# A change to a kernel

A Trainium2 kernel in Tile for eight cores. Each change is traced through the code before it is run; then its result is given, and at the end why.

## The inputs

From the reference program:

~~~python
D_MODEL = 1024
BATCH = 1
SEQ = 1024
DEPTH = 1
DEC_BATCH = 1
DEC_SEQ = 512
PAST_LEN = 128
ATTN_WIDTH = D_MODEL // 2
CONV_WIDTH = D_MODEL - ATTN_WIDTH
HEAD_DIM = 64
N_HEADS = ATTN_WIDTH // HEAD_DIM
N_KV_HEADS = 2
KV_GROUP = N_HEADS // N_KV_HEADS
KV_WIDTH = N_KV_HEADS * HEAD_DIM
IN_WIDTH = ATTN_WIDTH + 2 * KV_WIDTH + 2 * CONV_WIDTH
CONV_K = 31
GRID_W = 64
ROPE_THETA = 10000.0
AXIS_DIM = HEAD_DIM // 2
Q_BLOCK = 128
N_EXPERTS = 16
EXPERT_FF = 2 * D_MODEL
CAPACITY_FACTOR = 2
EPS = 1e-6
kernel_name = "hymba_attn_conformer_ec_moe_encoder"
_drawn_inputs = setup_float32
def setup_float32(seed: int = 0) -> dict:
    key = jax.random.key(0)
    ks = jax.random.split(key, 20)
    f32 = jnp.float32
    def nrm(k, shape, scale):
        return jax.random.normal(k, shape, f32) * scale
    def gain(k, shape):
        return 1.0 + 0.02 * jax.random.normal(k, shape, f32)
    return {
        "x_prompt": nrm(ks[0], (BATCH, SEQ, D_MODEL), 1.0),
        "x_sample": nrm(ks[1], (DEC_BATCH, DEC_SEQ, D_MODEL), 1.0),
        "attn_norm_g": gain(ks[2], (DEPTH, D_MODEL)),
        "w_in": nrm(ks[3], (DEPTH, D_MODEL, IN_WIDTH), D_MODEL ** -0.5),
        "q_norm_g": gain(ks[4], (DEPTH, HEAD_DIM)),
        "k_norm_g": gain(ks[5], (DEPTH, HEAD_DIM)),
        "conv_dw_w": nrm(ks[6], (DEPTH, CONV_K, CONV_WIDTH), CONV_K ** -0.5),
        "conv_dw_b": nrm(ks[7], (DEPTH, CONV_WIDTH), 0.02),
        "conv_ln_g": gain(ks[8], (DEPTH, CONV_WIDTH)),
        "conv_ln_b": nrm(ks[9], (DEPTH, CONV_WIDTH), 0.02),
        "attn_out_g": gain(ks[10], (DEPTH, ATTN_WIDTH)),
        "conv_out_g": gain(ks[11], (DEPTH, CONV_WIDTH)),
        "w_out": nrm(ks[12], (DEPTH, D_MODEL, D_MODEL), D_MODEL ** -0.5),
        "ffn_norm_g": gain(ks[13], (DEPTH, D_MODEL)),
        "w_router": nrm(ks[14], (DEPTH, D_MODEL, N_EXPERTS), D_MODEL ** -0.5),
        "w_gate": nrm(ks[15], (DEPTH, N_EXPERTS, D_MODEL, EXPERT_FF), D_MODEL ** -0.5),
        "w_up": nrm(ks[16], (DEPTH, N_EXPERTS, D_MODEL, EXPERT_FF), D_MODEL ** -0.5),
        "w_down": nrm(ks[17], (DEPTH, N_EXPERTS, EXPERT_FF, D_MODEL), EXPERT_FF ** -0.5),
    }
def setup_float32(seed=0):
    import zlib
    import numpy as np
    out = dict(_drawn_inputs(seed))
    spreads = {}
    factors = {'q_norm_g': 4.269,
     'k_norm_g': 3.853,
     'conv_ln_g': 4.043,
     'conv_ln_b': 4.695,
     'attn_out_g': 4.389,
     'conv_out_g': 4.23,
     'ffn_norm_g': 4.272}
    for name, (base, spread) in spreads.items():
        noise = np.random.default_rng([zlib.crc32(name.encode()), seed]).standard_normal(out[name].shape)
        drawn = base * np.exp(spread * noise) if base else spread * noise
        out[name] = __import__('jax').numpy.asarray(drawn.astype(out[name].dtype))
    for name, factor in factors.items():
        out[name] = (out[name] * factor).astype(out[name].dtype)
    return out
def setup_inputs():
    return {k: jnp.asarray(v).astype(jnp.bfloat16) for k, v in setup_float32(0).items()}
~~~

## The kernel

This version passes the check below. Parts that the changes do not touch are left out, as marked.

~~~python
import contextlib
import numpy as np
import concourse.bass as bass
import concourse.tile as tile
from concourse import mybir
F32 = mybir.dt.float32
BF = mybir.dt.bfloat16
FP = mybir.dt.float16
ACT = mybir.ActivationFunctionType
ALU = mybir.AluOpType
AX = mybir.AxisListType
ET = mybir.EngineType
GRP = [list(range(8))]
EPS = 1e-6
# ... lines 15 to 35 left out
def _tables():
# ... lines 37 to 48 left out
    pc = np.zeros((8, 128, 8 + 256), np.float32)
# ... lines 50 to 66 left out
    return c16, c32, pc, np.arange(1024, dtype=np.float16)[None]
def kernel(tc, ins, outs):
    nc = tc.nc
    pe, dve, act, pool, sp = nc.tensor, nc.vector, nc.scalar, nc.gpsimd, nc.sync
    pid = sp.partition_id()
    xp, xs = ins["x_prompt"][0], ins["x_sample"][0]
# ... lines 73 to 77 left out
    with contextlib.ExitStack() as st:
        RG = st.enter_context(tc.tile_pool(name="RG", bufs=1))
        cst = st.enter_context(tc.tile_pool(name="cst", bufs=1))
# ... lines 81 to 83 left out
        dr = st.enter_context(tc.tile_pool(name="dr", bufs=1, space=bass.MemoryType.DRAM))
        st.enter_context(tc.manual_schedule(engines={ET.PE, ET.SP}))
        def R(shape, dt, name, kb):
            return RG.tile(shape, dt, name=name, offset=int(kb * KB))
        def T2(shape, dt, name):
            return f2.tile(shape, dt, name=name, tag="f2")
        def PS(shape, dt, name):
            return ps.tile(shape, dt, name=name, tag="b")
        def S(shape, name, dt=F32):
            n = int(np.prod(shape[1:])) * mybir.dt.size(dt)
            tag = 32 if n <= 32 else 64 if n <= 64 else 1024 if n > 512 else 512
            return sm.tile(shape, dt, name=name, tag=f"s{tag}", bufs=(24 if tag == 32 else 4))
# ... lines 96 to 107 left out
        sp.dma_start(out=x0[:], in_=xp[bass.ds(pid * 128, 128), :])
# ... lines 109 to 111 left out
        sp.dma_start(out=xt1[0:16, :], in_=xp[bass.ds((pid * 128 + 1008) % 1024, 16), :])
        sp.dma_start(out=xt1[16:32, :], in_=xp[bass.ds((pid * 128 + 128) % 1024, 16), :])
        sp.dma_start(out=xt1[32:48, :], in_=xs[bass.ds((pid * 64 + 496) % 512, 16), :])
        sp.dma_start(out=xt1[48:112, :], in_=xs[bass.ds(pid * 64, 64), :])
        sp.dma_start(out=xt1[112:128, :], in_=xs[bass.ds((pid * 64 + 64) % 512, 16), :])
        wkv = R([128, 8, 256], BF, "wkv", 24)
        sp.dma_start(out=wkv[:], in_=win[:, :, 512:768])
        pcs = cst.tile([128, 264], F32, name="pcs")
        sp.dma_start(out=pcs[:], in_=pc_t[bass.ds(pid, 1), :, :].rearrange("a p c -> (a p) c"))
        dwr = R([32, 512], BF, "dwr", 148)
        pool.memset(dwr[:], 0.0)
        act.dma_start(out=dwr[0:31, :], in_=ins["conv_dw_w"][0])
        qkg = cst.tile([128, 2, 64], BF, name="qkg")
        act.dma_start(out=qkg[:, 0, :], in_=ins["q_norm_g"][0, :].partition_broadcast(128))
# ... lines 126 to 134 stand in the diff
            if h == 0:
                sp.dma_start(out=wq[:], in_=win[:, :, 0:512])
        sp.dma_start(out=xS2[0:64, :], in_=xs[bass.ds(pid * 64, 64), :])
        sp.dma_start(out=xS2[64:128, :], in_=xs[bass.ds(pid * 64, 64), :])
        dwb = cst.tile([128, 4], BF, name="dwb")
        act.dma_start(out=dwb[:], in_=ins["conv_dw_b"][0, :].rearrange("(c p) -> p c", p=128), allow_slow_non_contiguous=True)
        gb = R([128, 4, 512], BF, "gb", 154)
        for i, nm in enumerate(("attn_out_g", "conv_out_g", "conv_ln_g", "conv_ln_b")):
            act.dma_start(out=gb[:, i, :], in_=ins[nm][0, :].partition_broadcast(128))
        gff = R([128, 1024], BF, "gff", 158)
        act.dma_start(out=gff[:], in_=ins["ffn_norm_g"][0, :].partition_broadcast(128))
        wr = cst.tile([128, 8, 16], BF, name="wr")
        act.dma_start(out=wr[:], in_=ins["w_router"][0].rearrange("(k p) e -> p k e", p=128))
        wo = R([128, 8, 1024], BF, "wo", 124)
        sp.dma_start(out=wo[:], in_=ins["w_out"][0].rearrange("(k p) c -> p k c", p=128))
        ident, iota, i32, sel = c16[:, 0:128], c16[:, 128:256], c16[:, 256:288], c16[0:32, 288:320]
        tokid = c16[:, 320:328]
        identf, tri, pair, onesf = c32[:, 0:128], c32[:, 128:256], c32[:, 256:384], c32[:, 384:512]
# ... lines 153 to 160 left out
        def load_chunk(e, i):
            kind, c = ORDER[i]
            t = R([128, 4096], BF, f"w{kind}{e}{c}", 8 * i)
            if kind == "d":
                v = t[:].rearrange("p (k c) -> p k c", k=16)
                src = ins["w_down"][0, e].rearrange("(k p) c -> p k c", p=128)[:, :, c * 256:(c + 1) * 256]
            else:
                v = t[:].rearrange("p (k c) -> p k c", k=8)
                w = ins["w_gate"] if kind == "g" else ins["w_up"]
# ... lines 170 to 177 stand in the diff
                pe.matmul(pdw[32 * j:32 * j + 32, g, :], lhsT=dwr[:, 32 * g:32 * g + 32], rhs=sel[:, 8 * j:8 * j + 8],
                          start=True, stop=True)
        Wd = R([128, 8, 16, 32], FP, "Wd", 68)
        dwp = cst.tile([128, 16, 8], F32, name="dwp")
        act.copy(dwp[:], pdw[:])
        xT = R([128, 8, 2, 256], FP, "xT", 140)
# ... lines 184 to 189 left out
        for ti, (xt, pf, xh, eng) in enumerate(((x0, pf0, xh0, dve), (xt1, pf1, xh1, pool))):
# ... lines 191 to 228 left out
        def rope(src, rows, nh, j, s, out, rs):
            T = rows.stop - rows.start
# ... lines 231 to 245 left out
        KA, KB_, VA, qA, qB = [None] * 2, [None] * 2, [None] * 2, [None] * 2, [None] * 2
        AT = 76
        KA[0] = R([128, 2, 8, 128], FP, "KA0", AT)
        KA[1] = R([128, 2, 8, 64], FP, "KA1", AT + 4)
        KB_[0] = R([68, 2, 8, 128], FP, "KB0", AT + 6)
        KB_[1] = R([68, 2, 8, 64], FP, "KB1", AT + 10)
        VA[0] = R([128, 8, 2, 129], FP, "VA0", AT + 12)
        VA[1] = R([128, 4, 2, 129], FP, "VA1", AT + 16.25)
        qA[0] = R([128, 8, 128], FP, "qA0", AT + 18.5)
        qB[0] = R([68, 8, 128], FP, "qB0", AT + 20.5)
        qA[1] = cst.tile([128, 2, 4, 64], FP, name="qA1")
        qB[1] = R([68, 2, 4, 64], FP, "qB1", AT + 22.5)
        pool.memset(KB_[0][64:68], -1.0)
        pool.memset(KB_[1][64:68], -1.0)
        pkP = PS([128, 256], F32, "pk")
        n = 0
        for hl in range(2):
# ... lines 263 to 276 stand in the diff
        pR = PS([128, 256], F32, "pR")
        for ti in range(2):
            D = S([128, 128], "D")
            dve.tensor_scalar(D[:], identf, xn_rs[:, 0:1] if ti == 0 else rsm[:], None, op0=ALU.mult)
            pe.matmul(pR[:, ti * 128:(ti + 1) * 128], lhsT=onesf, rhs=D[:], start=True, stop=True)
        dve.tensor_copy(Rb[:, 16:144], pR[:, 0:128])
        dve.tensor_copy(Rb[:, 144:256], pR[:, 144:256])
        dve.tensor_copy(Rb[:, 0:16], pR[:, 128:144])
        def k_side(s, src_k, src_v, vrows, T, rsi):
            kss = S([128, 2], "kss")
            for h in range(2):
                j2 = S([128, 64], "j2")
                act.activation(j2[0:T], src_k[:, h * 64:(h + 1) * 64], ACT.Square, accum_out=kss[0:T, h:h + 1])
            krs = S([128, 2], "krs")
            rsq(krs[0:T], kss[0:T], 1.0 / 64, eq[0:T, 1, rsi:rsi + 1], 2)
            kf = S([128, 2, 64], "kf")
            rope(src_k, slice(0, T), 2, 1, s, kf[0:T], krs[0:T])
            kh = S([128, 2, 2, 64], "kh", FP)
            kl = S([128, 2, 64], "kl", FP)
            dve.tensor_copy(kh[0:T], kf[0:T].unsqueeze(2).to_broadcast([T, 2, 2, 64]))
            dve.tensor_tensor(kl[0:T], kf[0:T], kh[0:T, :, 0, :], op=ALU.subtract)
            vf = S([128, 2, 64], "vf")
            act.activation(vf[vrows], src_v, ACT.Copy, scale=xn_rs[vrows, rsi:rsi + 1])
            vs = cst.tile([128, 2, 129], FP, name=f"vs{s}")
            pool.memset(vs[vrows, :, 64:65], 1.0)
            act.copy(vs[vrows, :, 0:64], vf[vrows])
            pool.tensor_tensor(vs[vrows, :, 65:129], vf[vrows], vs[vrows, :, 0:64], op=ALU.subtract)
            return kh, kl, vs
        def k_transpose(s, kh, kl, T):
            pka = PS([128, 2, T], FP, "pka")
            pkb = PS([64, 2, T], FP, "pkb")
            for h in range(2):
                pe.transpose(pka[:, h, :], kh[0:T, h, :, :].rearrange("p a d -> p (a d)"), ident[:T, :T])
            for h in range(2):
                pe.transpose(pkb[:, h, :], kl[0:T, h, :], ident[:T, :T])
            ka = R([128, 2, T], FP, f"ksa{s}", 152 + 0.5 * s)
            kb = R([64, 2, T], FP, f"ksb{s}", 153 + 0.5 * s)
# ... lines 314 to 348 stand in the diff
            i1 = cc.remote_dma_broadcast_einops(KA[0][:], kaP[:], remote_sem=r1, repeat="R p h t -> S p h R t")
            i2 = cc.remote_dma_broadcast_einops(KB_[0][0:64], kbP[:], remote_sem=r1, repeat="R p h t -> S p h R t")
            i3 = cc.remote_dma_broadcast_einops(VA[0][:].rearrange("p r h d -> p r (h d)"), vsP[:].rearrange("p h d -> p (h d)"),
# ... lines 352 to 384 stand in the diff
            ss = S([128, 8], "qss")
            dve.tensor_reduce(ss[:, 0:nh], sq[:].rearrange("p (h d) -> p h d", d=64), axis=AX.X, op=ALU.add)
            rs = S([128, 8], "qrs")
            rsq(rs[:, 0:nh], ss[:, 0:nh], 1.0, eq[:, 0, rsi:rsi + 1], nh)
            qf = T2([128, nh, 64], F32, "qf")
            rope(src, slice(0, 128), nh, 0, s, qf[:], rs[:, 0:nh])
            qh = T2([128, nh, 2, 64], FP, "qh")
            if s == 0:
                parts = ((slice(0, 128), slice(0, 4), 0), (slice(0, 128), slice(4, 8), 1))
            else:
                parts = ((slice(0, 64), slice(0, 4), 0), (slice(64, 128), slice(0, 4), 1))
            for rows, hs, hi in parts:
                act.copy(qh[rows, hs, hi, :], qf[rows, hs, :])
# ... lines 398 to 426 stand in the diff
                              i32.unsqueeze(1).to_broadcast([128, 16, 32]), op=ALU.mult)
        Kf = [KA[s][:].rearrange("p h r t -> p h (r t)") for s in range(2)]
        Lf = [KB_[s][:].rearrange("p h r t -> p h (r t)") for s in range(2)]
# ... lines 430 to 436 stand in the diff
                    h = g * 4 + i
                    pm = PS([128, 512], F32, "pm")
# ... lines 439 to 463 stand in the diff
        dve.tensor_tensor(nm[:], mx[:, 0], mx[:, 1], op=ALU.max)
        def max_rows(g):
            pn = PS([128, 128], FP, "pn")
            pe.transpose(pn[64:68, :], nm[:, g * 4:(g + 1) * 4], ident, tile_position=(0, 64))
            dve.tensor_tensor(qB[0][64:68, g * 4:(g + 1) * 4, :], pn[64:68, :].unsqueeze(1).to_broadcast([4, 4, 128]),
                              pcs[64:68, 1:5].unsqueeze(2).to_broadcast([4, 4, 128]), op=ALU.mult)
        def scores(g, r):
            p = PS([128, 512], F32, "pst")
            pe.matmul(p[:], lhsT=Kf[0][:, g, r * 128:(r + 1) * 128],
                      rhs=qA[0][:, g * 4:(g + 1) * 4, :].rearrange("p h t -> p (h t)"), start=True, stop=False)
            pe.matmul(p[:], lhsT=Lf[0][0:68, g, r * 128:(r + 1) * 128],
                      rhs=qB[0][0:68, g * 4:(g + 1) * 4, :].rearrange("p h t -> p (h t)"), start=False, stop=True)
# ... lines 476 to 486 left out
        at = [T2([128, 512], F32, "at") for _ in range(2)]
# ... lines 488 to 493 left out
        def pass1_s():
            for ip in range(2):
                for g in range(2):
                    pm = PS([128, 512], F32, "pm")
                    rows = slice(64 * g, 64 * g + 64)
                    pe.matmul(pm[:], lhsT=qA[1][rows, g, 2 * ip:2 * ip + 2, :].rearrange("p i t -> p (i t)"),
                              rhs=Kf[1][rows, g, :], start=True, stop=True)
                    dve.reduce_max(mxs[:, g, ip:ip + 1], pm[:], axis=AX.X)
        def max_rows_s(g):
            pn = PS([128, 128], FP, "pn")
            pe.transpose(pn[64:66, :], mxs[:, g, :], ident, tile_position=(0, 64))
            dve.tensor_tensor(qB[1][64:66, g].rearrange("p (a b) t -> p a (b t)", a=2), pn[64:66, :].unsqueeze(1).to_broadcast([2, 2, 128]),
                              pcs[64:66, 5:7].unsqueeze(2).to_broadcast([2, 2, 128]), op=ALU.mult)
        def scores_s(g, r):
            p = PS([128, 256], F32, "pst")
            pe.matmul(p[:], lhsT=Kf[1][:, g, r * 128:(r + 1) * 128], rhs=qA[1][:, g].rearrange("p i t -> p (i t)"),
                      start=True, stop=False)
            pe.matmul(p[:], lhsT=Lf[1][0:66, g, r * 128:(r + 1) * 128], rhs=qB[1][0:66, g].rearrange("p i t -> p (i t)"),
                      start=False, stop=True)
            act.activation(PTs[:, r, g, :], p[:], ACT.Exp)
        povs = [None, None]
        def pv_s(g):
            povs[g] = PS([128, 2, 65], F32, "pov")
            n = 0
            for r in range(4):
                for ip in range(2):
                    for hl in range(2):
                        w = 65 if hl == 0 else 64
                        pe.matmul(povs[g][:, ip, 0:w], lhsT=PTs[:, r, g, ip * 128:(ip + 1) * 128],
                                  rhs=VA[1][:, r, g, 65 * hl:65 * hl + w], start=n == 0, stop=n == 15, skip_group_check=True)
                        n += 1
            rc = S([128, 2], "rc")
            dve.reciprocal(rc[:], povs[g][:, :, 64])
            for i2 in range(2):
                rows = slice(64 * i2, 64 * i2 + 64)
                o = at[1][0:64, g * 256:(g + 1) * 256].rearrange("p (a b d) -> p a b d", a=2, b=2)[:, :, i2, :]
# ... lines 530 to 539 stand in the diff
            dve.bn_aggr(mv[:T], st6[:T])
            rl = S([128, 1], "rl")
            rsq(rl[:T], mv[:T, 1:2], 1.0, EPS, 1)
            z = T2([128, 512], F32, "z")
            dve.tensor_scalar(z[:T], pcv[:T], mv[:T, 0:1], rl[:T], op0=ALU.subtract, op1=ALU.mult)
            pool.tensor_tensor(z[:T], z[:T], gb[:T, 2, :], op=ALU.mult)
            pool.tensor_tensor(z[:T], z[:T], gb[:T, 3, :], op=ALU.add)
            tz = T2([128, 512], F32, "tz")
            act.activation(tz[:T], z[:T], ACT.Tanh, scale=0.5)
            dve.scalar_tensor_tensor(z[:T], tz[:T], 1.0, z[:T], op0=ALU.add, op1=ALU.mult)
            return z
        def split_norm(s, v, gi, eps):
            T = 128 if s == 0 else 64
            ss = S([128, 1], "ss")
            junk = T2([128, 512], BF, "junk")
            act.activation(junk[:T], v[:T], ACT.Square, accum_out=ss[:T])
            rs = S([128, 1], "rs")
            rsq(rs[:T], ss[:T], 1.0 / 512, eps, 1)
            dve.scalar_tensor_tensor(v[:T], v[:T], rs[:T], gb[:T, gi, :], op0=ALU.mult, op1=ALU.mult)
            o = T2([128, 2, 512], FP, "hl")
            act.copy(o[:T, 0], v[:T])
            dve.tensor_tensor(o[:T, 1], v[:T], o[:T, 0], op=ALU.subtract)
            return o
        mT = [R([128, 16, 128], FP, "mT0", 144), R([128, 16, 64], FP, "mT1", 152)]
        def mix_T(s, o, j):
            T = 128 if s == 0 else 64
            pa = PS([128, 8, T], FP, "pa")
            for hl in range(2):
                for k in range(4):
                    pe.transpose(pa[:, hl * 4 + k, :], o[:T, hl, k * 128:(k + 1) * 128], ident[:T, :T])
            (act.copy if j == 0 else dve.tensor_copy)(mT[s][:, 8 * j:8 * j + 8, :], pa[:])
        cz = [conv_post(0), None]
# ... lines 572 to 605 stand in the diff
        for hh in range(2):
            for hl in range(2):
# ... lines 608 to 613 stand in the diff
                for k in range(4):
# ... lines 615 to 622 stand in the diff
            T = 128 if s == 0 else 64
            x1 = X1[s]
            W = 1024 if s == 0 else 512
            pf = T2([128, 512], F32, "pf")
            hh = [T2([128, 2, 512], FP, "hh") for _ in range(W // 512)]
            ss = S([128, 2], "ss2")
            hT = [T2([128, 8, T], FP, "hT") for _ in range(2)]
            nb = W // 512
            pfs = [pf] + [T2([128, 512], F32, "pf") for _ in range(nb - 1)]
            gv = []
            for b in range(nb):
                if s == 0:
                    dve.tensor_tensor(pfs[b][:], x1[:, b * 512:(b + 1) * 512], gff[:, b * 512:(b + 1) * 512], op=ALU.mult)
                else:
                    for v in range(2):
                        rows = slice(64 * v, 64 * v + 64)
# ... lines 639 to 681 left out
            for b in range(nb):
                act.activation(h2[:, b * 512:(b + 1) * 512], pfs[b][:], ACT.Copy, scale=rs[:])
            with tc.collective(replica_groups=GRP, shared_outs=[rowd[s][:]], sems=1, stream=f"aff{s}") as cc:
                (r,) = cc.sems
                inc = cc.remote_dma_broadcast_einops(rowd[s][:], aT[:, 0:T], remote_sem=r, rearrange="R (S a) t -> S a R t")
                cc.wait_inc(r, inc, acquire=[rowd[s][:]])
            with tc.collective(replica_groups=GRP, shared_outs=[hd[s][:]], sems=1, stream=f"h{s}") as cc:
                (r,) = cc.sems
                inc = 0
                if s == 0:
                    inc += cc.remote_dma_broadcast_einops(hd[0][:], h2[:], remote_sem=r, repeat="R p f -> S (R p) f")
                else:
                    for v in range(2):
# ... lines 695 to 716 stand in the diff
        L = cst.tile([128, 6], F32, name="L")
        LA = cst.tile([128, 8, 6], F32, name="LA")
        xg = [[R([128, 8, 128], FP, "xgP0", 96), R([128, 8, 64], FP, "xgS0", 146)],
              [R([128, 8, 128], FP, "xgP1", 98), R([128, 8, 64], FP, "xgS1", 147)]]
        ac = [R([128, 16, 128], BF, "acP", 140), R([128, 16, 64], BF, "acS", 144)]
        def rank_load(e, s):
# ... lines 723 to 725 left out
            sp.dma_start(out=col[:, 0:nt], in_=flat.rearrange("(j p) -> p j", p=128), allow_slow_non_contiguous=True)
            row = R([128, n], F32, f"row{e}{s}", 100 + 4 * e if s == 0 else 108 + 2 * e)
            sp.dma_start(out=row[:], in_=flat.partition_broadcast(128))
            return row, col
        def rank(e, s, rc):
            n, cap, nt = SQ[s]
            row, col = rc
            tg = S([128, 8, 2], "tg", FP)
# ... lines 734 to 761 left out
            else:
                rows = slice(64 * e, 64 * e + 64)
# ... lines 764 to 777 left out
        def drain(g):
            for _ in g:
                pass
        def gate_up(e, s, hooks=()):
            cap = SQ[s][1]
            per = 256 // cap
            hooks = list(hooks)
            for m0 in range(0, 16, per):
                pab = PS([128, 2, per, cap], F32, "pab")
                for j, kd in enumerate("gu"):
                    for i in range(per):
                        m = m0 + i
                        w = wch[(e, kd, m // 4)]
                        for k in range(8):
                            pe.matmul(pab[:, j, i, :], lhsT=w[:, k, (m % 4) * 128:(m % 4 + 1) * 128], rhs=xg[e][s][:, k, :],
                                      start=(j == 0 and i == 0 and k == 0), stop=(j == 1 and i == per - 1 and k == 7),
                                      skip_group_check=True)
# ... lines 795 to 804 stand in the diff
                drain(h)
        Rp = [R([128, 2, 8, 64], BF, f"Rp{e}", 148 + 2 * e) for e in range(2)]
        Rs = R([128, 2, 8, 64], BF, "Rs", 152)
        def down_p(e):
            Op = T2([128, 2, 8, 64], BF, "Op")
            for a in range(2):
                py = PS([128, 512], F32, "py")
# ... lines 812 to 816 left out
                act.copy(Op[:, a, 0:4], f[:, 0:4])
                dve.tensor_copy(Op[:, a, 4:8], f[:, 4:8])
                with tc.collective(replica_groups=GRP, shared_outs=[Rp[e][:, a]], sems=1, stream="down") as cc:
                    (r,) = cc.sems
                    i1 = cc.remote_dma_broadcast_einops(Rp[e][:, a], Op[:, a], remote_sem=r, rearrange="R p S f -> S p R f")
                    cc.wait_inc(r, i1, acquire=[Rp[e][:, a]])
                yield
        def down_s(e):
# ... lines 825 to 832 left out
            act.copy(Os[:], py[:].rearrange("p (s f) -> p s f", s=8))
            rs_ = Rs[64 * e:64 * e + 64]
            with tc.collective(replica_groups=GRP, shared_outs=[rs_], sems=1, stream="down") as cc:
                (r,) = cc.sems
                inc = 0
                for v in range(2):
                    inc += cc.remote_dma_broadcast_einops(rs_[:, v], Os[64 * v:64 * v + 64], remote_sem=r,
                                                          rearrange="R p S f -> S p R f")
# ... lines 841 to 850 stand in the diff
            (r,) = cc.sems
            inc = 0
            for a in range(2):
                inc += cc.remote_dma_broadcast_einops(XDp[:, :, a, :], X1[0][:, a * 512:(a + 1) * 512].rearrange("p (s f) -> p s f", s=8),
                                                      remote_sem=r, rearrange="R p S f -> S p R f")
# ... lines 856 to 870 stand in the diff
            cc.wait_inc(r, inc, acquire=[LA[:]])
        Gp = [R([128, 8, 1024], FP, "Gp0", 100), R([128, 8, 1024], FP, "Gp1", 124)]
        Gs = R([128, 8, 512], FP, "Gs", 116)
        def gmat(G, n, c):
            for r in range(8):
                dve.tensor_scalar(G[:, r, :], io[:, 0:n], LA[:, r, c:c + 1], LA[:, r, c + 1:c + 2], op0=ALU.is_equal, op1=ALU.mult)
# ... lines 877 to 879 left out
        accP = [PS([128, 4, 2, 64], F32, f"acc{i}") for i in range(2)]
        def combine_p(e, halves):
            for b in range(2):
                for t in range(4):
                    lo = (b * 4 + t) * 128
# ... lines 885 to 888 left out
        def out_p(a):
# ... lines 890 to 892 left out
            with tc.collective(replica_groups=GRP, shared_outs=[ya[a][:]], sems=1, stream=f"out{a}") as cc:
                (r,) = cc.sems
                inc = cc.remote_dma_broadcast_einops(ya[a][:], yb[:], remote_sem=r, repeat="R p t f -> S p t R f")
                cc.wait_inc(r, inc, acquire=[ya[a][:]])
# ... lines 897 to 914 left out
        sp.dma_start(out=xds[:], in_=xd1[:].rearrange("(t p) v f -> p t v f", p=128))
# ... lines 916 to 918 left out
        with tc.collective(replica_groups=GRP, shared_outs=[yas[:]], sems=1, stream="out2") as cc:
            (r,) = cc.sems
            inc = cc.remote_dma_broadcast_einops(yas[:].rearrange("p t v r f -> p (t v) r f"), ys[:].rearrange("p t v f -> p (t v) f"),
                                                 remote_sem=r, repeat="R p g f -> S p g R f")
            cc.wait_inc(r, inc, acquire=[yas[:]])
        sp.dma_start(out=outs[1][0].rearrange("(t p) c -> p t c", p=128), in_=yas[:].rearrange("p t v r f -> p t (v r f)"))
~~~

## The check

Each version is built for the chip and then run in the instruction-level simulator with its race detector on. The run must end, and the outputs must be finite and agree with the reference within bounds. A version can fail by a data race, a semaphore race, a deadlock, NaN or inf, wrong values, a read of memory that it has not written, or a refusal by the build. The simulator fills memory that was never written with NaN and refuses most reads of bytes that still belong to an earlier tile. Tile gives a tile its slot at its first write; tiles of one tag take their slots in the order in which the code first writes them, while other ready work may be reordered; a deadlock over slots is found when the kernel is built.

## Change 1, to the kernel above

~~~diff
--- before.py
+++ after.py
@@ -126,9 +126,9 @@
         act.dma_start(out=qkg[:, 1, :], in_=ins["k_norm_g"][0, :].partition_broadcast(128))
         c32 = cst.tile([128, 512], F32, name="c32")
         act.dma_start(out=c32[:], in_=c32_t[:, :])
-        wcv = R([128, 8, 512], BF, "wcv", 28)
-        wcg = R([128, 8, 512], BF, "wcg", 36)
-        wq = R([128, 8, 512], BF, "wq", 44)
+        wcv = R([128, 8, 512], BF, "wcv", 36)
+        wcg = R([128, 8, 512], BF, "wcg", 44)
+        wq = R([128, 8, 512], BF, "wq", 28)
         for h in range(2):
             sp.dma_start(out=wcv[:, :, h * 256:(h + 1) * 256], in_=win[:, :, 768 + h * 256:768 + (h + 1) * 256])
             sp.dma_start(out=wcg[:, :, h * 256:(h + 1) * 256], in_=win[:, :, 1280 + h * 256:1280 + (h + 1) * 256])
@@ -170,8 +170,6 @@
                 src = w[0, e].rearrange("(k p) c -> p k c", p=128)[:, :, c * 512:(c + 1) * 512]
             sp.dma_start(out=v, in_=src)
             wch[(e, kind, c)] = v
-        for i in range(3):
-            load_chunk(0, i)
         pdw = PS([128, 16, 8], F32, "pdw")
         for g in range(16):
             for j in range(4):
@@ -263,14 +261,6 @@
             for k in range(8):
                 pe.matmul(pkP[:], lhsT=xT[:, k, hl, 16:144], rhs=wkv[:, k, :], start=n == 0, stop=n == 15)
                 n += 1
-        pkS = PS([128, 128], F32, "pk")
-        n = 0
-        for hl in range(2):
-            for k in range(8):
-                for v in range(2):
-                    pe.matmul(pkS[64 * v:64 * v + 64, :], lhsT=xT[:, k, hl, 176:240], rhs=wkv[:, k, v * 128:(v + 1) * 128],
-                              start=n == 0, stop=n == 15)
-                n += 1
         Rb = cst.tile([128, 256], F32, name="Rb")
         rsm = S([128, 1], "rsm")
         dve.tensor_tensor(rsm[:], xn_rs[:, 1:2], hmask, op=ALU.mult)
@@ -314,35 +304,47 @@
             dve.tensor_copy(ka[:], pka[:])
             act.copy(kb[:], pkb[:])
             return ka, kb
+        CW = ((0, 160, 128), (160, 96, 64))
         conv_pc = {}
-        def conv_proj(c):
+        def conv_proj(s, c):
+            lo, w, _ = CW[s]
             pc = PS([128, 2, 256], F32, "pc")
-            for j, w in enumerate((wcv, wcg)):
+            for j, wt in enumerate((wcv, wcg)):
                 n = 0
                 for hl in range(2):
                     for k in range(8):
-                        pe.matmul(pc[:, j, :], lhsT=w[:, k, c * 128:(c + 1) * 128], rhs=xT[:, k, hl, :],
+                        pe.matmul(pc[:, j, 0:w], lhsT=wt[:, k, c * 128:(c + 1) * 128], rhs=xT[:, k, hl, lo:lo + w],
                                   start=n == 0, stop=n == 15)
                         n += 1
-            conv_pc[c] = pc
-        Uhl = R([128, 4, 2, 256], FP, "Uhl", 148)
-        ud = dr.tile([512, 2, 256], FP, name="ud")
-        def glu(c):
-            pc = conv_pc[c]
-            a = S([128, 256], "ga")
-            dve.tensor_tensor(a[:], pc[:, 1, :], Rb[:], op=ALU.mult)
-            th = S([128, 256], "th")
+            conv_pc[s, c] = pc
+        Uhl = [R([128, 4, 2, 160], FP, "Uhl0", 148), R([128, 4, 2, 96], FP, "Uhl1", 150.5)]
+        ud = [dr.tile([512, 320], FP, name="ud0"), dr.tile([512, 192], FP, name="ud1")]
+        USH = [R([128, 16, 316], FP, "USH0", 52), R([128, 16, 188], FP, "USH1", 52 + 10112 / 1024)]
+        def glu(s, c):
+            lo, w, _ = CW[s]
+            pc = conv_pc[s, c]
+            a = S([128, w], "ga")
+            dve.tensor_tensor(a[:], pc[:, 1, 0:w], Rb[:, lo:lo + w], op=ALU.mult)
+            th = S([128, w], "th")
             act.activation(th[:], a[:], ACT.Tanh, scale=0.5)
-            cr = S([128, 256], "cr")
-            dve.tensor_tensor(cr[:], pc[:, 0, :], Rb[:], op=ALU.mult)
-            u = S([128, 256], "u")
+            cr = S([128, w], "cr")
+            dve.tensor_tensor(cr[:], pc[:, 0, 0:w], Rb[:, lo:lo + w], op=ALU.mult)
+            u = S([128, w], "u")
             dve.scalar_tensor_tensor(u[:], th[:], 1.0, cr[:], op0=ALU.add, op1=ALU.mult)
-            act.copy(Uhl[:, c, 0, :], u[:])
-            dve.tensor_tensor(Uhl[:, c, 1, :], u[:], Uhl[:, c, 0, :], op=ALU.subtract)
-            act.dma_start(out=ud[c * 128:(c + 1) * 128], in_=Uhl[:, c])
+            act.copy(Uhl[s][:, c, 0, :], u[:])
+            dve.tensor_tensor(Uhl[s][:, c, 1, :], u[:], Uhl[s][:, c, 0, :], op=ALU.subtract)
+            sp.dma_start(out=ud[s][c * 128:(c + 1) * 128], in_=Uhl[s][:, c].rearrange("p a t -> p (a t)"))
+            n = 2 * w - 4
+            src = ud[s][c * 128:(c + 1) * 128].rearrange("(g c) x -> c g x", c=32)
+            for j in range(4):
+                sp.dma_start(out=USH[s][32 * j:32 * j + 32, 4 * c:4 * c + 4, :], in_=src[:, :, j + 1:j + 1 + n])
         khP, klP, vsP = k_side(0, pkP[:, 0:128], pkP[:, 128:256], slice(0, 128), 128, 0)
-        khS, klS, vsS = k_side(1, pkS[0:64, :], pkS[64:128, :], slice(64, 128), 64, 2)
-        conv_proj(0)
+        pqP = PS([128, 512], F32, "pq")
+        n = 0
+        for hl in range(2):
+            for k in range(8):
+                pe.matmul(pqP[:], lhsT=xT[:, k, hl, 16:144], rhs=wq[:, k, :], start=n == 0, stop=n == 15)
+                n += 1
         kaP, kbP = k_transpose(0, khP, klP, 128)
         with tc.collective(replica_groups=GRP, shared_outs=[KA[0][:], KB_[0][0:64], VA[0][:]], sems=2, stream="kp") as cc:
             r1, r2 = cc.sems
@@ -352,33 +354,6 @@
                                                 remote_sem=r2, repeat="R p f -> S p R f")
             cc.wait_inc(r1, i1 + i2, acquire=[KA[0][:], KB_[0][0:64]])
             cc.wait_inc(r2, i3, acquire=[VA[0][:]])
-        kaS, kbS = k_transpose(1, khS, klS, 64)
-        Vd = dr.tile([512, 258], FP, name="Vd")
-        with tc.collective(replica_groups=GRP, shared_outs=[KA[1][:], KB_[1][0:64], Vd[:]], sems=2, stream="ks") as cc:
-            r1, r2 = cc.sems
-            i1 = cc.remote_dma_broadcast_einops(KA[1][:], kaS[:], remote_sem=r1, repeat="R p h t -> S p h R t")
-            i2 = cc.remote_dma_broadcast_einops(KB_[1][0:64], kbS[:], remote_sem=r1, repeat="R p h t -> S p h R t")
-            i3 = cc.remote_dma_broadcast_einops(Vd[:], vsS[64:128].rearrange("p h d -> p (h d)"),
-                                                remote_sem=r2, repeat="R p f -> S (R p) f")
-            cc.wait_inc(r1, i1 + i2, acquire=[KA[1][:], KB_[1][0:64]])
-            cc.wait_inc(r2, i3, acquire=[Vd[:]])
-        act.dma_start(out=VA[1][:].rearrange("p j h d -> p j (h d)"), in_=Vd[:].rearrange("(j p) f -> p j f", p=128))
-        glu(0)
-        pqP = PS([128, 512], F32, "pq")
-        n = 0
-        for hl in range(2):
-            for k in range(8):
-                pe.matmul(pqP[:], lhsT=xT[:, k, hl, 16:144], rhs=wq[:, k, :], start=n == 0, stop=n == 15)
-                n += 1
-        conv_proj(1)
-        pqS = PS([128, 256], F32, "pq")
-        n = 0
-        for hl in range(2):
-            for k in range(8):
-                for v in range(2):
-                    pe.matmul(pqS[64 * v:64 * v + 64, :], lhsT=xT[:, k, hl, 176:240], rhs=wq[:, k, v * 256:(v + 1) * 256],
-                              start=n == 0, stop=n == 15)
-                n += 1
         def q_side(s, src, nh, rsi):
             sq = T2([128, nh * 64], F32, "sq")
             act.activation(sq[:], src, ACT.Square)
@@ -398,29 +373,60 @@
                 dve.tensor_tensor(qh[rows, hs, 1 - hi, :], qf[rows, hs, :], qh[rows, hs, hi, :], op=ALU.subtract)
             return qh
         qhP = q_side(0, pqP[:], 8, 0)
-        glu(1)
-        conv_proj(2)
-        qhS = q_side(1, pqS[:], 4, 2)
-        glu(2)
+        conv_proj(0, 0)
+        glu(0, 0)
+        conv_proj(0, 1)
+        glu(0, 1)
+        load_chunk(0, 0)
+        conv_proj(0, 2)
+        glu(0, 2)
         pqa = PS([128, 8, 128], FP, "pqa")
         for h in range(8):
             pe.transpose(pqa[:, h, :], qhP[:, h].rearrange("p a d -> p (a d)"), ident)
         dve.tensor_copy(qA[0][:], pqa[:])
         act.copy(qB[0][0:64, 0:4, :], pqa[0:64, 0:4, :])
         act.copy(qB[0][0:64, 4:8, :], pqa[64:128, 4:8, :])
-        conv_proj(3)
-        pqb = PS([128, 4, 2, 64], FP, "pqb")
-        for h in range(4):
-            pe.transpose(pqb[:, h].rearrange("p g t -> p (g t)"), qhS[:, h].rearrange("p a d -> p (a d)"), ident)
-        dve.tensor_copy(qA[1][:], pqb[:].rearrange("p i g t -> p g i t"))
-        act.copy(qB[1][0:64, 0], pqb[0:64, :, 0, :])
-        act.copy(qB[1][0:64, 1], pqb[64:128, :, 1, :])
-        glu(3)
-        USH = R([128, 2, 16, 252], FP, "USH", 52)
-        for j in range(4):
-            for hl in range(2):
-                act.dma_start(out=USH[32 * j:32 * j + 32, hl],
-                              in_=ud[:].rearrange("(g c) h t -> h c g t", c=32)[hl][:, :, j + 1:j + 253])
+        conv_proj(0, 3)
+        glu(0, 3)
+        load_chunk(0, 1)
+        load_chunk(0, 2)
+        pkS = PS([128, 128], F32, "pk")
+        n = 0
+        for hl in range(2):
+            for k in range(8):
+                for v in range(2):
+                    pe.matmul(pkS[64 * v:64 * v + 64, :], lhsT=xT[:, k, hl, 176:240], rhs=wkv[:, k, v * 128:(v + 1) * 128],
+                              start=n == 0, stop=n == 15)
+                n += 1
+        pqS = PS([128, 256], F32, "pq")
+        n = 0
+        for hl in range(2):
+            for k in range(8):
+                for v in range(2):
+                    pe.matmul(pqS[64 * v:64 * v + 64, :], lhsT=xT[:, k, hl, 176:240], rhs=wq[:, k, v * 256:(v + 1) * 256],
+                              start=n == 0, stop=n == 15)
+                n += 1
+        khS, klS, vsS = k_side(1, pkS[0:64, :], pkS[64:128, :], slice(64, 128), 64, 2)
+        qhS = q_side(1, pqS[:], 4, 2)
+        load_chunk(0, 3)
+        Vd = dr.tile([512, 258], FP, name="Vd")
+        def kq_s():
+            kaS, kbS = k_transpose(1, khS, klS, 64)
+            with tc.collective(replica_groups=GRP, shared_outs=[KA[1][:], KB_[1][0:64], Vd[:]], sems=2, stream="ks") as cc:
+                r1, r2 = cc.sems
+                i1 = cc.remote_dma_broadcast_einops(KA[1][:], kaS[:], remote_sem=r1, repeat="R p h t -> S p h R t")
+                i2 = cc.remote_dma_broadcast_einops(KB_[1][0:64], kbS[:], remote_sem=r1, repeat="R p h t -> S p h R t")
+                i3 = cc.remote_dma_broadcast_einops(Vd[:], vsS[64:128].rearrange("p h d -> p (h d)"),
+                                                    remote_sem=r2, repeat="R p f -> S (R p) f")
+                cc.wait_inc(r1, i1 + i2, acquire=[KA[1][:], KB_[1][0:64]])
+                cc.wait_inc(r2, i3, acquire=[Vd[:]])
+            sp.dma_start(out=VA[1][:].rearrange("p j h d -> p j (h d)"), in_=Vd[:].rearrange("(j p) f -> p j f", p=128))
+            pqb = PS([128, 4, 2, 64], FP, "pqb")
+            for h in range(4):
+                pe.transpose(pqb[:, h].rearrange("p g t -> p (g t)"), qhS[:, h].rearrange("p a d -> p (a d)"), ident)
+            dve.tensor_copy(qA[1][:], pqb[:].rearrange("p i g t -> p g i t"))
+            act.copy(qB[1][0:64, 0], pqb[0:64, :, 0, :])
+            act.copy(qB[1][0:64, 1], pqb[64:128, :, 1, :])
         for tg in range(8):
             eng = pool if tg % 2 else dve
             eng.tensor_tensor(Wd[:, tg], dwp[:, :, tg].unsqueeze(2).to_broadcast([128, 16, 32]),
@@ -430,7 +436,7 @@
         mx = cst.tile([128, 2, 8], F32, name="mx")
         dwbf = cst.tile([128, 4], F32, name="dwbf")
         dve.tensor_copy(dwbf[:], dwb[:])
-        CV = R([128, 4, 224], F32, "CV", 120)
+        CV = [R([128, 4, 128], F32, "CV0", 120), R([128, 4, 64], F32, "CV1", 122)]
         def pass1(i):
             for b in range(2):
                 for g in range(2):
@@ -439,25 +445,28 @@
                     rows = slice(64 * g, 64 * g + 64)
                     pe.matmul(pm[:], lhsT=qA[0][rows, h, :], rhs=Kf[0][rows, g, b * 512:(b + 1) * 512], start=True, stop=True)
                     dve.reduce_max(mx[:, b, h:h + 1], pm[:], axis=AX.X)
-        def conv(c):
-            po = PS([128, 224], F32, "po")
+        def conv(s, c):
+            _, w, T = CW[s]
+            po = PS([128, 128], F32, "po")
             n = 0
             for tg in range(8):
                 for hl in range(2):
                     for gg in range(4):
                         g = 4 * c + gg
-                        pe.matmul(po[32 * gg:32 * gg + 32, :], lhsT=Wd[:, tg, g, :], rhs=USH[:, hl, g, 4 * tg:4 * tg + 224],
+                        o = hl * w + 4 * tg
+                        pe.matmul(po[32 * gg:32 * gg + 32, 0:T], lhsT=Wd[:, tg, g, :], rhs=USH[s][:, g, o:o + T],
                                   start=n == 0, stop=n == 15)
                     n += 1
-            act.activation(CV[:, c, :], po[:], ACT.Identity, bias=dwbf[:, c:c + 1], scale=0.5)
+            act.activation(CV[s][:, c, :], po[:, 0:T], ACT.Identity, bias=dwbf[:, c:c + 1], scale=0.5)
+        kq_s()
         pass1(0)
+        conv(0, 0)
         pass1(1)
-        conv(0)
+        conv(0, 1)
         pass1(2)
-        conv(1)
+        conv(0, 2)
         pass1(3)
-        conv(2)
-        conv(3)
+        conv(0, 3)
         PT = [R([128, 8, 512], FP, f"PT{g}", 100 + 8 * g) for g in range(2)]
         PTs = R([128, 4, 2, 256], FP, "PTs", 116)
         nm = S([128, 8], "nm", FP)
@@ -530,10 +539,9 @@
                 dve.tensor_tensor(o, povs[g][rows, :, 0:64], rc[rows].unsqueeze(2).to_broadcast([64, 2, 64]), op=ALU.mult)
         def conv_post(s):
             T = 128 if s == 0 else 64
-            off = 0 if s == 0 else 160
             pcv = PS([128, 512], F32, "pcv")
             for c in range(4):
-                pe.transpose(pcv[:T, c * 128:(c + 1) * 128], CV[:, c, off:off + T], identf)
+                pe.transpose(pcv[:T, c * 128:(c + 1) * 128], CV[s][:, c, :], identf)
             st6 = S([128, 6], "st6")
             mv = S([128, 2], "mv")
             dve.bn_stats(st6[:T], pcv[:T])
@@ -572,34 +580,19 @@
         max_rows(0)
         for r in range(8):
             scores(0, r)
-        pass1_s()
         max_rows(1)
         co0 = split_norm(0, cz[0], 1, 4 * EPS)
         for r in range(8):
             scores(1, r)
             pv(0, r)
         att_out(0)
-        max_rows_s(0)
-        max_rows_s(1)
         mix_T(0, co0, 1)
         for r in range(8):
             pv(1, r)
-            if r % 2 == 0:
-                scores_s(0, r // 2)
         att_out(1)
         ao0 = split_norm(0, at[0], 0, EPS)
-        for r in range(4):
-            scores_s(1, r)
-        cz[1] = conv_post(1)
-        pv_s(0)
-        pv_s(1)
         xrP = R([128, 1024], BF, "xrP", 140)
-        sp.dma_start(out=xrP[:], in_=xp[bass.ds(pid * 128, 128), :])
         xrS = R([128, 512], BF, "xrS", 142)
-        for v in range(2):
-            sp.dma_start(out=xrS[64 * v:64 * v + 64, :], in_=xs[bass.ds(pid * 64, 64), v * 512:(v + 1) * 512])
-        for i in range(3, 12):
-            load_chunk(0, i)
         X1 = [R([128, 1024], F32, "X1p", 148), R([128, 512], F32, "X1s", 152)]
         pmP = [PS([128, 512], F32, "pmP") for _ in range(2)]
         n = 0
@@ -608,6 +601,10 @@
                 for k in range(4):
                     pe.matmul(pmP[hh][:], lhsT=mT[0][:, 8 + hl * 4 + k, :], rhs=wo[:, 4 + k, hh * 512:(hh + 1) * 512],
                               start=(hl == 0 and k == 0), stop=False)
+        conv_proj(1, 0)
+        glu(1, 0)
+        conv_proj(1, 1)
+        glu(1, 1)
         mix_T(0, ao0, 0)
         for hh in range(2):
             for hl in range(2):
@@ -615,8 +612,6 @@
                     pe.matmul(pmP[hh][:], lhsT=mT[0][:, hl * 4 + k, :], rhs=wo[:, k, hh * 512:(hh + 1) * 512],
                               start=False, stop=(hl == 1 and k == 3))
             dve.tensor_tensor(X1[0][:, hh * 512:(hh + 1) * 512], pmP[hh][:], xrP[:, hh * 512:(hh + 1) * 512], op=ALU.add)
-        co1 = split_norm(1, cz[1], 1, 4 * EPS)
-        ao1 = split_norm(1, at[1], 0, EPS)
         rowd = [dr.tile([2, 8, 128], F32, name="rd0"), dr.tile([2, 8, 64], F32, name="rd1")]
         hd = [dr.tile([1024, 1024], FP, name="hd0"), dr.tile([512, 1024], FP, name="hd1")]
         def router(s):
@@ -695,22 +690,45 @@
                         inc += cc.remote_dma_broadcast_einops(hd[1][:, v * 512:(v + 1) * 512], h2[64 * v:64 * v + 64, :],
                                                               remote_sem=r, repeat="R p f -> S (R p) f")
                 cc.wait_inc(r, inc, acquire=[hd[s][:]])
-        mix_T(1, co1, 1)
-        mix_T(1, ao1, 0)
-        pmS = PS([128, 512], F32, "pmS")
-        n = 0
-        for j, (kk, wk) in enumerate(((8, 4), (0, 0))):
-            for hl in range(2):
-                for k in range(4):
-                    for v in range(2):
-                        pe.matmul(pmS[64 * v:64 * v + 64, :], lhsT=mT[1][:, kk + hl * 4 + k, :],
-                                  rhs=wo[:, wk + k, v * 512:(v + 1) * 512], start=n == 0, stop=n == 15)
-                    n += 1
+        conv_proj(1, 2)
+        glu(1, 2)
+        conv_proj(1, 3)
+        glu(1, 3)
+        sp.dma_start(out=xrP[:], in_=xp[bass.ds(pid * 128, 128), :])
+        for v in range(2):
+            sp.dma_start(out=xrS[64 * v:64 * v + 64, :], in_=xs[bass.ds(pid * 64, 64), v * 512:(v + 1) * 512])
         router(0)
-        for v in range(2):
-            rows = slice(64 * v, 64 * v + 64)
-            dve.tensor_tensor(X1[1][rows], pmS[rows], xrS[rows], op=ALU.add)
-        router(1)
+        def sample_1():
+            pass1_s()
+            max_rows_s(0)
+            max_rows_s(1)
+            for r in range(4):
+                scores_s(0, r)
+            for r in range(4):
+                scores_s(1, r)
+            for c in range(4):
+                conv(1, c)
+            cz[1] = conv_post(1)
+            pv_s(0)
+            pv_s(1)
+        def sample_2():
+            co1 = split_norm(1, cz[1], 1, 4 * EPS)
+            ao1 = split_norm(1, at[1], 0, EPS)
+            mix_T(1, co1, 1)
+            mix_T(1, ao1, 0)
+            pmS = PS([128, 512], F32, "pmS")
+            n = 0
+            for j, (kk, wk) in enumerate(((8, 4), (0, 0))):
+                for hl in range(2):
+                    for k in range(4):
+                        for v in range(2):
+                            pe.matmul(pmS[64 * v:64 * v + 64, :], lhsT=mT[1][:, kk + hl * 4 + k, :],
+                                      rhs=wo[:, wk + k, v * 512:(v + 1) * 512], start=n == 0, stop=n == 15)
+                        n += 1
+            for v in range(2):
+                rows = slice(64 * v, 64 * v + 64)
+                dve.tensor_tensor(X1[1][rows], pmS[rows], xrS[rows], op=ALU.add)
+            router(1)
         SQ = ((1024, 128, 8), (512, 64, 4))
         io = cst.tile([128, 1024], FP, name="io")
         sp.dma_start(out=io[:], in_=io_t[0:1, :].rearrange("a n -> (a n)").partition_broadcast(128))
@@ -795,10 +813,11 @@
                 sl = S([128, per, cap], "sl")
                 act.activation(sl[:], pab[:, 0], ACT.Silu)
                 dve.tensor_tensor(ac[s][:, m0:m0 + per, :], sl[:], pab[:, 1], op=ALU.mult)
-                while hooks:
+                left = 3
+                while hooks and left:
                     try:
                         next(hooks[0])
-                        break
+                        left -= 1
                     except StopIteration:
                         hooks.pop(0)
             for h in hooks:
@@ -841,10 +860,17 @@
                 cc.wait_inc(r, inc, acquire=[rs_])
         rl = {}
         rl[0, 0] = rank_load(0, 0)
+        sample_1()
+        rank00 = rank(0, 0, rl[0, 0])
+        for _ in range(4):
+            next(rank00)
+        sample_2()
+        drain(rank00)
         rl[0, 1] = rank_load(0, 1)
         rl[1, 0] = rank_load(1, 0)
         rl[1, 1] = rank_load(1, 1)
-        drain(rank(0, 0, rl[0, 0]))
+        for i in range(4, 12):
+            load_chunk(0, i)
         XDp = R([128, 8, 2, 64], F32, "XDp", 154)
         xd1 = dr.tile([512, 2, 64], F32, name="xd1")
         with tc.collective(replica_groups=GRP, shared_outs=[XDp[:], xd1[:]], sems=1, stream="res") as cc:
@@ -856,15 +882,15 @@
                 inc += cc.remote_dma_broadcast_einops(xd1[:, a, :], X1[1][64 * a:64 * a + 64].rearrange("p (s f) -> p s f", s=8),
                                                       remote_sem=r, rearrange="R p S f -> S (R p) f")
             cc.wait_inc(r, inc, acquire=[XDp[:], xd1[:]])
-        gate_up(0, 0, [rank(0, 1, rl[0, 1])])
+        gate_up(0, 0, [rank(0, 1, rl[0, 1]), rank(1, 0, rl[1, 0]), rank(1, 1, rl[1, 1])])
         drain(down_p(0))
-        gate_up(0, 1, [rank(1, 0, rl[1, 0])])
+        gate_up(0, 1)
         for i in range(8):
             load_chunk(1, i)
         down_s(0)
         for i in range(8, 12):
             load_chunk(1, i)
-        gate_up(1, 0, [rank(1, 1, rl[1, 1])])
+        gate_up(1, 0)
         with tc.collective(replica_groups=GRP, shared_outs=[LA[:]], sems=1, stream="lists") as cc:
             (r,) = cc.sems
             inc = cc.remote_dma_broadcast_einops(LA[:], L[:], remote_sem=r, repeat="R p f -> S p R f")
~~~

### Trace

1. Hunks in order.
   - `wq` moves to 28 KB, `wcv` to 36 KB, `wcg` to 44 KB.
   - The early `load_chunk(0, 0..2)` goes away and is spread over later places.
   - `pkS` moves later.
   - `conv_proj`, `glu`, `Uhl`, `ud` and `USH` become per stream `s`, with `CW = ((0, 160, 128), (160, 96, 64))`. The `ud`/`USH` transfers go to the `sp` queue.
   - The stream-1 key and query transposes, with the key and value broadcasts and the `VA[1]` load, move into `kq_s()`.
   - `CV` splits in two, and `conv(s, c)` uses a 128-column `po`.
   - `conv_post` reads `CV[s]`.
   - The stream-1 score, mix and router work moves into `sample_1()` and `sample_2()`. `conv_proj(1, 0..3)` goes between and after the `pmP` matmuls. The `xrP`/`xrS` loads go after `glu(1, 3)`.
   - `gate_up` advances its hooks up to three steps per trip; ranks and chunk loads are reordered.

2. Placement of the projections: `wkv` is 8*256*2 = 4096 B, so 24–28 KB. `wq` covers 28–36, `wcv` 36–44, `wcg` 44–52. They do not overlap. `load_chunk(0, 3)` takes 24–32 KB, over `wkv` and the first half of `wq`. It follows the `pkS` and `pqS` loops in the text, which are the last readers of both. `wcv` and `wcg` begin at 36, above chunk 3. The remaining chunks start only after `sample_2()`. This closes.

3. Convolution arithmetic. `USH0` is 16*316*2 = 10112 B, from 52 KB to 61.875 KB. `USH1` is 16*188*2 = 6016 B, ending at 67.75 KB, below `Wd` at 68. For s=0, n = 2*160-4 = 316; the last source slice is 4:320 of a 320-wide row. In `conv`, the largest offset is hl=1, tg=7: 160+28 = 188, plus 128 gives 316. For s=1: 96+28+64 = 188, and the source slice 4:192 ends at the row. For tg=3, hl=0, s=0 the slice is 12:140. The high half at tg=7 reads 28:156, with j=3 adding 4, which ends at column 160 and does not run into the low half. All indices fit.

4. `pc` in PSUM: [128, 2, 256] fp32 is 2048 B, one bank. `pc[:, 0, 0:w]` finishes its group before `pc[:, 1, 0:w]` starts with `start=n == 0`. The PSUM page of the Trainium skill states that such a start clears the bits and not the data, so the finished half survives. `po[:, 0:T]` keeps its four quadrants, each with its own start. Fine.

5. Early stream-0 order: `glu(0, c)` reads `Rb`, written from `pR` earlier. `pqP` precedes `q_side(0, ...)`. `kq_s()` runs before `pass1(0)`, and `khS`, `klS`, `qhS` exist by then. `Vd` is acquired by `cc.wait_inc(r2, i3, acquire=[Vd[:]])` before the `sp` load to `VA[1]`. These names have writers before readers.

6. Next, the late uses of `xT`. `xT = R([128, 8, 2, 256], FP, "xT", 140)` is 8*2*256*2 = 8192 B, so it spans 140–148 KB. `conv_proj(1, c)` reads `xT[:, k, hl, lo:lo + w]` with lo=160, w=96, for k = 0..7, so it needs all eight k slabs of 1 KB. Does another tile sit there by then? `mT[0]` is `R([128, 16, 128], FP, "mT0", 144)`: 16*128*2 = 4096 B, 144–148 KB, exactly k = 4..7 of `xT`.

7. Order of these two in the new text:
   - `mix_T(0, co0, 1)` writes `mT[0][:, 8:16, :]` by `dve.tensor_copy`, after `att_out(0)`.
   - PE then issues the first `pmP` loop, with `lhsT=mT[0][:, 8 + hl * 4 + k, :]`.
   - Only then come `conv_proj(1, 0)` and `conv_proj(1, 1)`; (1, 2) and (1, 3) come after the `X1[0]` adds.

   In the old text every `conv_proj` stood before `pass1`, so `xT` was finished before `mT[0]` was written. Now it is live across that write.

8. Can the scheduler reorder out of it? Slots are given at the first write, and a tile's release depends on all its accessors. `mT0` therefore needs the release of `xT`, which needs the last matmul of `conv_proj(1, 3)`. PE is under `tc.manual_schedule(engines={ET.PE, ET.SP})`, so its order is the text's: `pmP` matmul on `mT[0]`, then `conv_proj(1, 0)`, and so on to (1, 3). The `pmP` matmul waits for the `mT[0]` copy; the copy waits for `xT`; `xT` waits for PE work behind that same matmul. That is a closed cycle on every schedule.

9. Is there a second one? `Uhl1` is 4*2*96*2 = 1536 B at 150.5–152 KB, and `X1p` covers 148–152 KB. `glu(1, 0)` and `glu(1, 1)` write `Uhl[1]` before the `X1[0]` adds, and `glu(1, 2)`, `glu(1, 3)` write it after. The `X1p` slot needs the end of `Uhl1`. By itself this is not closed through `X1[0]` unless something orders the later `glu` behind `X1`: `pmP` must be read by the adds before its banks free, and the vector queue may reorder. The overlap remains suspect, though the bank count of the `"b"` tag is left out.

10. The residual input: `dve.tensor_tensor(X1[0][:, ...], pmP[hh][:], xrP[:, ...], op=ALU.add)` reads `xrP`. Its only printed writer, `sp.dma_start(out=xrP[:], in_=xp[...])`, now stands after `glu(1, 3)`, hence after that read in the text. `xrP` at 140–142 KB also lies inside `xT`, which explains the move, but the move puts the load behind its consumer. In the text this is a read with no prior write; a load recorded later is ordered after the read, not before it. If the kernel reached simulation, the simulator would refuse it, since those bytes still belong to `xT`. `xrS` is read only in `sample_2()`, after its load, so it is fine.

11. Remaining places. `sample_1()` reads `CV[1]` through `conv_post(1)` after four `conv(1, c)`. `at[1]` and `cz[1]` now live over router(0)'s many `T2` tiles; the `f2` count is left out, so nothing is concluded. `rank00` is advanced four times, but its yields are left out. `gate_up` with `left = 3` still finishes every hook, in its loop or through the `drain(h)` at the end. The `gate_up(0, 1)` call without hooks runs after ranks (0, 1), (1, 0) and (1, 1) are drained by the first call, so `xg` is filled.

12. Weighing. Two faults are certain from the printed lines: the slot cycle `xT` / `mT0` with PE in text order, and the `xrP` read ahead of its load. The slot cycle is met during scheduling in the build; the unwritten read would be caught later, by the simulator, unless the builder objects to it first. The forecast is a deadlock found when the kernel is built, with a read of unwritten memory as the second possibility.

Verdict before the run: it deadlocks (chance of passing: 3 in 100).

### Result

The version deadlocked.

~~~text
concourse.bass_interp.DeadlockException: Deadlock detected!
Tile XDp_2456 (needed by I-2459, InstRemoteDMABroadcastHostgenTriggerAnt from kernel.py::876) is waiting for a slot of tag 'offset=157696 bytes=4096 bufs=1 align_bytes=32' of pool 'RG' (bufs=1); all of that tag's slots are held by gb_152.
Tile mT0_1156 (needed by I-1336, InstTensorCopy from kernel.py::578) is waiting for a slot of tag 'offset=147456 bytes=4096 bufs=1 align_bytes=32' of pool 'RG' (bufs=1); live tiles on the bytes of that tag's free slots: xT_235.
If the tiles on a line above must be live at the same time, raise bufs= for their tag or give some of them another tag.
If tiles on the same bytes must be live at the same time, give one of them other bytes, for example with offset= or a larger ring window.
Core 0, ins I-1422, InstMatmult from kernel.py::602 deadlocked waiting for instruction I-1336, InstTensorCopy from kernel.py::578 to complete in instruction I-1422
Core 0, ins I-1423, InstMatmult from kernel.py::602 deadlocked waiting for instruction I-1336, InstTensorCopy from kernel.py::578 to complete in instruction I-1423
Core 0, ins I-1423, InstMatmult from kernel.py::602 deadlocked waiting for instruction I-1422, InstMatmult from kernel.py::602 to start in instruction I-1423
Core 0, ins I-1424, InstMatmult from kernel.py::602 deadlocked waiting for instruction I-1423, InstMatmult from kernel.py::602 to start in instruction I-1424
Core 0, ins I-1427, InstMatmult from kernel.py::602 deadlocked waiting for instruction I-1336, Ins
~~~

## Trying a fix

Step 8 found it: I-1336 (line 578) is the `mT[0]` copy in `mix_T`, held by `xT_235` at 147456 bytes; I-1422 is a `pmP` matmul of line 602. `XDp` behind `gb_152` follows. Step 10's early `xrP` read needs mending too.

~~~diff
--- before.py
+++ after.py
@@ -587,4 +587,12 @@
             pv(0, r)
         att_out(0)
+        conv_proj(1, 0)
+        glu(1, 0)
+        conv_proj(1, 1)
+        glu(1, 1)
+        conv_proj(1, 2)
+        glu(1, 2)
+        conv_proj(1, 3)
+        glu(1, 3)
         mix_T(0, co0, 1)
         for r in range(8):
@@ -594,4 +602,7 @@
         xrP = R([128, 1024], BF, "xrP", 140)
         xrS = R([128, 512], BF, "xrS", 142)
+        sp.dma_start(out=xrP[:], in_=xp[bass.ds(pid * 128, 128), :])
+        for v in range(2):
+            sp.dma_start(out=xrS[64 * v:64 * v + 64, :], in_=xs[bass.ds(pid * 64, 64), v * 512:(v + 1) * 512])
         X1 = [R([128, 1024], F32, "X1p", 148), R([128, 512], F32, "X1s", 152)]
         pmP = [PS([128, 512], F32, "pmP") for _ in range(2)]
@@ -602,8 +613,4 @@
                     pe.matmul(pmP[hh][:], lhsT=mT[0][:, 8 + hl * 4 + k, :], rhs=wo[:, 4 + k, hh * 512:(hh + 1) * 512],
                               start=(hl == 0 and k == 0), stop=False)
-        conv_proj(1, 0)
-        glu(1, 0)
-        conv_proj(1, 1)
-        glu(1, 1)
         mix_T(0, ao0, 0)
         for hh in range(2):
@@ -691,11 +698,4 @@
                                                               remote_sem=r, repeat="R p f -> S (R p) f")
                 cc.wait_inc(r, inc, acquire=[hd[s][:]])
-        conv_proj(1, 2)
-        glu(1, 2)
-        conv_proj(1, 3)
-        glu(1, 3)
-        sp.dma_start(out=xrP[:], in_=xp[bass.ds(pid * 128, 128), :])
-        for v in range(2):
-            sp.dma_start(out=xrS[64 * v:64 * v + 64, :], in_=xs[bass.ds(pid * 64, 64), v * 512:(v + 1) * 512])
         router(0)
         def sample_1():
~~~

All readers of `xT` now precede the first write of `mT[0]`, and the last use of `Uhl[1]` precedes `X1[0]`. The residual loads follow `xT` and precede the adds. No byte is placed anew. The risk lies in left-out counts: `f2` slots around `router(0)` and `sample_1()`, PSUM banks, and the yields of `rank00`. The message names no other wait, so a pass is more likely than not. Chance of passing: 72 in 100.

The patched version passed the check.

The run confirms that with all four `conv_proj(1, c)` calls ahead of `mix_T(0, co0, 1)` the build ends and the check passes; the patched version was not run on a chip. The patch cures the fault. It gives up placing those calls between the `pmP` loops and before `router(0)`. The forecast's "names no other wait" is false: the message also lists `XDp`. The move of the `xrP` load was not tested alone.

## Why change 1 failed

The rule that decides is that tiles placed on shared bytes keep the program order of their first writes, each waiting for the last use of the tiles written earlier there. It comes from Tile's source, and the message shows it at work.

The `XDp` line is likely a consequence: `gb` still has readers in `sample_1()` and `sample_2()`, which are not reached.

On a chip. The build stops while the instructions are being ordered, so no program exists and nothing reaches a chip.

The trace in hindsight. The forecast before the first run was right. Steps 6 to 8 decided it.

Step 11 is false in "`at[1]` and `cz[1]` now live over router(0)'s many `T2` tiles": `cz[1] = conv_post(1)` and `pv_s`, the printed writer of `at[1]`, run inside `sample_1()`, after `router(0)`. That step's space doubt rested on left-out lines.

Step 10's early read of `xrP` is real in the text, but the message does not show it. In the patched version the load precedes the adds. Step 9's doubt about `X1p` over `Uhl1` (148–152 against 150.5–152 KB) is not settled by the deadlock. The patched version ends the use of `Uhl[1]` before the first write of `X1[0]`, so the question does not arise there. The sums of steps 2, 3 and 6 recount correctly.

To carry over. When a change moves an instruction later on a manually scheduled engine, list every tile at fixed offsets that shares bytes with one of its operands and is first written after that operand in the text. Check that no earlier instruction of the same engine waits for a write to a tile on that list. Check too that a load moved with it still precedes its reader.
